# A change to a kernel

A Trainium2 kernel in Tile. Each change is traced through the code before it is run; then its result is given, and at the end why.

## The inputs

From the reference program:

~~~python
D_MODEL = 1024
BATCH = 1
SEQ = 512
DEPTH = 2
N_BRANCH = 4
BRANCH_WIDTH = 256
HEAD_DIM = 64
N_HEADS = BRANCH_WIDTH // HEAD_DIM
MLA_Q_RANK = 256
MLA_KV_RANK = 128
MLA_NOPE_DIM = 64
MLA_ROPE_DIM = 32
MLA_V_DIM = BRANCH_WIDTH // N_HEADS
ROPE_BASE = 10000.0
CONV_CH = BRANCH_WIDTH
CONV_WIDTH = 31
FORGET_BIAS_INIT = 3.0
Q_BLOCK = 128
N_GROUPS = 4
EXPERTS_PER_GROUP = 8
N_EXPERTS = N_GROUPS * EXPERTS_PER_GROUP
TOP_K = 2
EXPERT_FF = 256
ROW_BLOCK = 128
NORM_EPS = 1e-5
IN_SPLITS = (MLA_Q_RANK, MLA_KV_RANK, MLA_ROPE_DIM, 3 * BRANCH_WIDTH, 2 * CONV_CH, 3 * BRANCH_WIDTH, N_HEADS, N_BRANCH * D_MODEL)
N_IN = sum(IN_SPLITS)
kernel_name = 'hybrid_mla_stickbreak_conformer_fox_hiermoe'
~~~

The reference program's inputs, by name, type and shape:

~~~text
x: float32 [1, 512, 1024]
positions: int32 [1, 512]
w_in: float32 [2, 1024, 6564]
b_gate: float32 [2, 4096]
b_forget: float32 [2, 4]
mla_q_norm: float32 [2, 256]
mla_kv_norm: float32 [2, 128]
mla_w_uq: float32 [2, 256, 384]
mla_w_ukv: float32 [2, 128, 512]
conv_w: float32 [2, 31, 256]
conv_b: float32 [2, 256]
conv_ln_g: float32 [2, 256]
conv_ln_b: float32 [2, 256]
w_branch: float32 [2, 4, 256, 1024]
w_o: float32 [2, 1024, 1024]
ln1_g: float32 [2, 1024]
ln1_b: float32 [2, 1024]
w_router_group: float32 [2, 1024, 4]
b_router_group: float32 [2, 4]
w_router_expert: float32 [2, 1024, 32]
b_router_expert: float32 [2, 32]
w_exp_gate: float32 [2, 32, 1024, 256]
w_exp_up: float32 [2, 32, 1024, 256]
w_exp_down: float32 [2, 32, 256, 1024]
ln2_g: float32 [2, 1024]
ln2_b: float32 [2, 1024]
~~~

## The kernel

This version passes the check below. Parts that the changes do not touch are left out, as marked.

~~~python
from contextlib import ExitStack
import ml_dtypes
import numpy as np
import concourse.bass as bass
import concourse.tile as tile
from concourse import mybir
from concourse._compat import with_exitstack
F32 = mybir.dt.float32
F32R = mybir.dt.float32r
BF = mybir.dt.bfloat16
I32 = mybir.dt.int32
U32 = mybir.dt.uint32
AF = mybir.ActivationFunctionType
OP = mybir.AluOpType
# ... lines 15 to 18 left out
L = 2
S = 512
D = 1024
KD = D // 128
# ... lines 23 to 25 left out
NE = 32
SLOTS = 1024
CAP = 128
HALF = 64
LEAD, WIDE = 4, 4
UNITS = (NE - WIDE) // 2 + WIDE
OVER = 16
NO_ROW = 2048.0
BOUND = "offsets follow from counts of the router's choices, which add up to the number of slots"
C_ID, C_SUF, C_STRICT, C_STEP, C_PRE, C_MISC = 0, 128, 256, 384, 896, 928
# ... lines 36 to 46 left out
class Op:
    def __init__(self, f=None, h=None, l=None):
        self.f, self.h, self.l = f, h, l
# ... lines 50 to 52 left out
def consts_array():
# ... lines 54 to 75 left out
    key = np.where(e < LEAD, 2.0 ** 20 * (LEAD - e), 0) + NE - 1 - e
    c[:, C_KEY:C_KEY + NE] = key
    c[:NE, C_KEYC] = key
    c[:, C_WIN:C_WIN + 4] = CAP * np.arange(4)
    c[:, C_UNIT:C_UNIT + UNITS + OVER] = CAP * np.arange(UNITS + OVER)
# ... lines 81 to 89 left out
def mixer_moe_kernel(ctx: ExitStack, tc: tile.TileContext, a, out, dbg=None):
    nc = tc.nc
    PE, ACT, DVE, POOL, SP = nc.tensor, nc.scalar, nc.vector, nc.gpsimd, nc.sync
    consts = ctx.enter_context(tc.tile_pool(name="consts", bufs=1))
    small = ctx.enter_context(tc.tile_pool(name="small", bufs=2))
# ... lines 95 to 101 stand in the diff
    FILL, ROPE_AT = "kqag", 5
    ONACT, DVE_STATS = (), ((0,), (3,))
    HOT = POOL
    assert UNITS + OVER <= C_ROW - C_UNIT
    order = mybir.DependencyInfo(mybir.DependencyClass.NoSync, mybir.DependencyReason.DATA)
    table = dict(pre=None, users=[])
    def act(out_, in_, func, **kw):
        inst = ACT.activation(out_, in_, func, **kw)
        if func not in (AF.Copy, AF.Identity, AF.Abs, AF.Square):
            if table["pre"] is not None:
                tc.add_manual_dep(inst.ins, table["pre"].ins.name, order, reason="activation table")
            table["users"].append(inst)
# ... lines 114 to 123 left out
    def mm(o, x, y, start, stop):
        if x.h is not None and y.h is not None:
# ... lines 126 to 130 left out
    def group(o, pairs):
        for i, (x, y) in enumerate(pairs):
# ... lines 133 to 140 left out
        return ps.tile([128, 512], F32, name="ps_" + tag, tag=tag, bufs=bufs)
    def ps_mm():
        return pbank("mm", 3)
    def ps_s():
        return pbank("s", 2)
    def ps_t():
        return pbank("t", 1)
    def ps_p():
        return pbank("p", 1)
# ... lines 150 to 170 stand in the diff
            self.todo, self.have, self.issued, self.limit, self.queue = [], [], 0, 1 << 30, SP
        def add(self, src):
            self.todo.append(src)
        def buffer(self):
            return self.pl.tile([128, self.width], F32, name=self.tag, tag=self.tag, bufs=self.bufs)
        def fill(self):
            while self.todo and len(self.have) < self.bufs - 1 and self.issued < self.limit:
                self.issued += 1
                src = self.todo.pop(0)
                if callable(src):
                    src = src()
                n = src.shape[-1]
                r = self.buffer()
                self.queue.dma_start(r[:, :n], src)
                self.have.append(r[:, :n])
        def get(self):
            self.fill()
            r = self.have.pop(0)
            self.fill()
            return r
    def split_chunk(pl, src, width, bufs):
        n = src.shape[-1]
        h = pl.tile([128, width], F32R, name="wh", tag="wh", bufs=bufs)
        l = pl.tile([128, width], F32R, name="wl", tag="wl", bufs=bufs)
        split(h[:, :n], l[:, :n], src)
        return h[:, :n], l[:, :n]
    def split_group(pl, raw, c):
        nk = raw.shape[-1] // c // 2
        hs = []
        for q in range(2):
            h, l = split_chunk(pl, raw[:, q * nk * c:(q + 1) * nk * c], GC, HLB)
            hs.append((h.rearrange("p (k c) -> p k c", c=c), l.rearrange("p (k c) -> p k c", c=c)))
        return lambda k, c0, c1: Op(h=hs[k // nk][0][:, k % nk, c0:c1], l=hs[k // nk][1][:, k % nk, c0:c1])
    def weave(main, *fillers):
        done = [0] * len(fillers)
        for i, f in enumerate(main):
# ... lines 207 to 232 left out
    raws.limit = 1
# ... lines 234 to 243 left out
    raws.limit = 1 << 30
# ... lines 245 to 249 left out
    bfc = consts.tile([128, 5, 128], BF, name="bfc")
    SP.dma_start(bfc, a["consts_bf"])
    id_b, caus_b, diag_b, pre_b = (bfc[:, j] for j in range(4))
    suf_r = consts.tile([128, 128], F32R, name="suf_r")
    act(suf_r, neg_suf, AF.Copy)
    ones_b = consts.tile([128, 128], BF, name="ones_b")
# ... lines 256 to 261 left out
    x1_dram = dram.tile([S, D], F32, name="x1_dram")
# ... lines 263 to 265 left out
    def mixer(l, wpool_, wts, raws, xpool, xh, xl, par, ready):
        X = Op(h=xh, l=xl)
# ... lines 268 to 322 left out
        def pv(py, hh, kt, v, h, t, first, last):
            PE.matmul(py[hh * 64:hh * 64 + 64, kt * 128:], v_get(v, kt, h), t, start=first, stop=last,
                      skip_group_check=True)
# ... lines 326 to 348 left out
        class sticks:
            def __init__(self, v):
                self.v, self.items = v, [(h, kt) for h in range(4) for kt in (3, 2, 1, 0)]
                self.pz, self.e, self.hl, self.at, self.acc, self.py = {}, {}, {}, {}, {}, {}
# ... lines 353 to 531 left out
        def ev_sbk(c, p):
            sbl.append(ap.tile([128, S], F32R, name="sbl", tag="u", bufs=UB))
# ... lines 534 to 681 left out
        class projection:
            def __init__(self, evac, c=256, widths=(128, 128)):
                self.evac, self.c, self.widths, self.w = evac, c, widths, []
# ... lines 685 to 718 left out
        at = max(at_k + 6, 10)
# ... lines 720 to 722 left out
        at = max(at + 1, at_q + 6)
# ... lines 724 to 727 left out
        with tc.manual_schedule():
            use_table("natural_log_exp_and_others")
            table["pre"] = None
            for i in range(max(20, at)):
                z, u = divmod(i, 4)
                first, loads = [], mid[i]
# ... lines 734 to 783 left out
        R = routing(rp)
        xsrc = a["x"] if l == 0 else x_dram
        r = []
        for t in range(4):
            r.append(rp.tile([128, D], F32, name="r", bufs=4))
# ... lines 789 to 797 left out
        wf = rp.tile([128, KD, 36], F32, name="wf")
        ws = rp.tile([128, 2, 36], F32, name="ws")
        st, mv, pw, pc, pl, xt = {}, {}, {}, {}, {}, {}
        def evac(t, hf, p):
            rv = r[t][:, hf * 512:(hf + 1) * 512]
            DVE.scalar_tensor_tensor(rv, rv, ALPHA, p, op0=OP.mult, op1=OP.add)
            if hf == 0:
                st[t] = small.tile([128, 2, 6], F32, name="st", bufs=4)
# ... lines 806 to 811 left out
        def normalize(t):
            evac(t, 1, pw.pop(t))
            m = mv[t] = small.tile([128, 4], F32, name="mv", bufs=4)
            DVE.bn_aggr(m[:, 0:2], st[t])
# ... lines 816 to 818 left out
        def columns(t):
            pc[t] = [ps_y(), ps_mm()] if t % 2 else [ps_s(), ps_s()]
            for k in range(KD):
                PE.transpose(pc[t][k // 4][:, k % 4 * 128:k % 4 * 128 + 128], r[t][:, k * 128:(k + 1) * 128], ident)
        def scaled(t):
            xt[t] = rp.tile([128, KD, 128], F32, name="xt", bufs=2)
            for k in range(KD):
                pk, gk, bk = (pc[t][k // 4][:, k % 4 * 128:k % 4 * 128 + 128], par[:, P_L1G + k:P_L1G + k + 1],
                              par[:, P_L1B + k:P_L1B + k + 1])
                if t == 3 and k < 4:
                    DVE.tensor_scalar(xt[t][:, k], pk, gk, bk, op0=OP.mult, op1=OP.add)
                else:
                    act(xt[t][:, k], pk, AF.Identity, scale=gk, bias=bk)
        def router(t):
            pl[t] = ps_t()
            for k in range(KD):
                PE.matmul(pl[t][:, :36], xt[t][:, k], wr[:, k], start=k == 0, stop=k == KD - 1)
        def logits(t):
            DVE.tensor_tensor(R.lg[:, t, :36], pl[t][:, :36], br, op=OP.add)
        def affine(t, eng=POOL, queue=POOL):
            eng.tensor_tensor(r[t], r[t], lng, op=OP.mult)
            eng.tensor_tensor(r[t], r[t], lnb, op=OP.add)
            queue.dma_start(x1_dram[t * 128:(t + 1) * 128], r[t])
        def fold_norm():
            for q, at in ((1, P_L1B), (0, P_L1G)):
                DVE.tensor_tensor(wf, wr, bc(par[:, at:at + KD, None], [128, KD, 36]), op=OP.mult)
                DVE.tensor_reduce(ws[:, q], wf.rearrange("p k n -> p n k"), axis=AX.X, op=OP.add)
        def fold_sums():
            p = ps_p()
            PE.matmul(p[:, :72], ones_n, ws.rearrange("p q n -> p (q n)"), start=True, stop=True)
            DVE.tensor_copy(ws[:, 0], p[:, :36])
            DVE.tensor_tensor(ws[:, 1], br, p[:, 36:72], op=OP.subtract)
# ... lines 851 to 865 stand in the diff
            act(m[:, 2:3], m[:, 1:2], AF.Sqrt, bias=eps_t)
            DVE.reciprocal(m[:, 2:3], m[:, 2:3])
        def raw_logits(t):
            lg = R.lg[:, t, :36]
            DVE.scalar_tensor_tensor(lg, ws[:, 0], mv[t][:, 0:1], pl[t][:, :36], op0=OP.mult, op1=OP.add)
            DVE.scalar_tensor_tensor(lg, lg, mv[t][:, 2:3], ws[:, 1], op0=OP.mult, op1=OP.add)
        def raw_affine(t):
            m, lo, hi = mv[t], slice(0, 512), slice(512, 1024)
            DVE.scalar_tensor_tensor(m[:, 3:4], m[:, 0:1], -1.0, m[:, 2:3], op0=OP.mult, op1=OP.mult)
            DVE.scalar_tensor_tensor(r[t][:, lo], r[t][:, lo], m[:, 0:1], lng[:, lo], op0=OP.subtract, op1=OP.mult)
            DVE.scalar_tensor_tensor(r[t][:, lo], r[t][:, lo], m[:, 2:3], lnb[:, lo], op0=OP.mult, op1=OP.add)
# ... lines 877 to 883 stand in the diff
        for q in range(2):
            raw = raws.get()
            for c in range(2):
                wo.append(wo_chunk(wts, HLB, raw[:, c * 1024:(c + 1) * 1024]))
        for t in range(4):
            evac(t, 0, po[t])
        project(0, 0, KD)
        normalize(0)
        fold_norm()
        project(1, 0, KD)
# ... lines 894 to 901 left out
        project(2, 4, KD)
        router(0)
# ... lines 904 to 906 left out
        logits(0)
        R.choose(0)
        columns(2)
        affine(2)
        scaled(2)
# ... lines 912 to 931 stand in the diff
            for c in range(2):
                for j in range(2):
# ... lines 934 to 955 stand in the diff
    def bc(x, shape):
        return x.to_broadcast(shape)
    class routing:
        def __init__(self, rp):
            U = lambda name, shape, dt=F32: rp.tile([128] + list(shape), dt, name=name)
            T = lambda name, shape, dt=F32: small.tile([128] + list(shape), dt, name=name, bufs=1)
            self.lg = T("lg", [4, 40])
            DVE.memset(self.lg[:, :, 36:], NEG)
            self.g8, self.e8 = T("g8", [4, 8]), T("e8", [4, 8])
            self.gi, self.ei = U("gi", [4, 8], U32), U("ei", [4, 8], U32)
            self.gsel, self.ml = U("gsel", [4, 4]), U("ml", [2, NE])
# ... lines 967 to 972 stand in the diff
            for t in ts:
                DVE.max(self.g8[:, t], lg[:, t, 32:])
            for t in ts:
                DVE.max_index(self.gi[:, t], self.g8[:, t], lg[:, t, 32:])
            for t in ts:
                DVE.tensor_tensor(self.gsel[:, t], num4, bc(self.gi[:, t, 0:1], [128, 4]), op=OP.not_equal)
            for t in ts:
                DVE.scalar_tensor_tensor(self.ml[:, t % 2].rearrange("p (g j) -> p g j", j=8),
                                         bc(self.gsel[:, t, :, None], [128, 4, 8]), NEG,
                                         lg[:, t, :32].rearrange("p (g j) -> p g j", j=8), op0=OP.mult, op1=OP.add)
            for t in ts:
                DVE.max(self.e8[:, t], self.ml[:, t % 2])
            for t in ts:
                DVE.max_index(self.ei[:, t], self.e8[:, t], self.ml[:, t % 2])
            n, w = len(ts), slice(ts[0], ts[-1] + 1)
            for dst, op in ((self.oo, OP.is_equal), (self.lt, OP.is_gt)):
                DVE.tensor_tensor(dst[:, :, w], bc(num32[:, None, None], [128, 2, n, NE]),
                                  bc(self.ei[:, w, 0:2, None], [128, n, 2, NE]).rearrange("p t q e -> p q t e"), op=op)
            for q, src in enumerate((self.oo, self.lt)):
                DVE.tensor_tensor(self.ob[:, q, w], src[:, 0, w], src[:, 1, w], op=OP.add)
        def count(self, t):
            ob = self.ob[:, 0, t]
            if t == 0:
                self.pr = ps_p()
            prv = self.pr[:, :128].rearrange("p (t e) -> p t e", e=NE)
            PE.matmul(prv[:, t], pre_b, ob, start=t == 0, stop=False, skip_group_check=True)
# ... lines 999 to 1004 stand in the diff
            pc = self.pc = ps_y()[:, :128]
            for t in range(4):
                PE.matmul(pc[:32], self.ob[:, 0, t], ones_b, start=t == 0, stop=t == 3)
        def slots(self, rp, scratch):
            T = lambda name, shape, dt=F32: rp.tile([128] + list(shape), dt, name=name)
            num8 = cst[:, C_MISC + 4:C_MISC + 12]
            tokid = cst[:, C_MISC + 56:C_MISC + 64].rearrange("p (w t) -> p w t", t=4)
# ... lines 1012 to 1018 stand in the diff
            PE.matmul(pst[:, 32:64], cnb[:32], ident[:32, :32], start=True, stop=True)
            prod = scratch[:, :8 * NE].rearrange("p (q t e) -> p q t e", t=4, e=NE)
            DVE.tensor_tensor(prod, self.oo, bc(prv[:, None], [128, 2, 4, NE]), op=OP.mult)
            slot = T("slot", [2, 4])
            DVE.tensor_reduce(slot, prod, axis=AX.X, op=OP.add)
            hi = T("hi", [2, 4, 1])
            DVE.tensor_scalar(hi[:, :, :, 0], slot, 63.5, TO_128, op0=OP.subtract, op1=OP.add)
            low = T("low", [2, 4])
            DVE.scalar_tensor_tensor(low, hi[:, :, :, 0], TO_128, slot, op0=OP.subtract, op1=OP.subtract)
            hone = T("hone", [2, 4, 8])
            DVE.scalar_tensor_tensor(hone.rearrange("p q t h -> p (q t) h"),
                                     bc(hi.rearrange("p q t o -> p (q t) o"), [128, 8, 8]), TO_128,
                                     bc(num8[:, None, :], [128, 8, 8]), op0=OP.subtract, op1=OP.is_equal)
            hval = T("hval", [2, 4, 2, 8], BF)
# ... lines 1033 to 1039 stand in the diff
                    for w in range(2):
                        PE.matmul(pt_[:, :8], rone[:, q, t], hval[:, q, t, w], start=q + t + w == 0,
                                  stop=q + t + w == 5)
            toki = small.tile([128, 8], I32, name="toki")
            DVE.tensor_copy(toki, pt_[:, :8])
            self.pst = pst
            self.prs = self.ep.tile([128, 4, NE], F32, name="prs", bufs=1)
            ACT.copy(self.prs, prv)
            self.oos = self.ep.tile([128, 2, 4, NE], BF, name="oos", bufs=1)
            DVE.tensor_copy(self.oos, self.oo)
            return toki
        def plan(self):
            T = lambda name, n: self.kp.tile([128, n], F32, name=name, bufs=1)
            tb, c = self.tb, self.cnb[:NE, 0:1]
            off_r, cnt_r = tb[:NE, 0], tb[:NE, 1]
            io = cst[:NE, C_MISC + 16:C_MISC + 48]
            col = T("plan", 16)[:NE]
            rank, full, cap, base, off, exc, nwin, ovw, end, ecol = (col[:, j:j + 1] for j in range(10))
            vb = col[:, 10:11]
            rows = col[:, 11:14]
            m32 = T("m32", NE)[:NE]
            key = T("key", NE)[:NE]
            keyc = T("keyc", 1)[:NE]
# ... lines 1063 to 1065 left out
            DVE.tensor_reduce(rank, m32, axis=AX.X, op=OP.add)
            perm = T("perm", NE)[:NE]
            DVE.tensor_scalar(perm, io, rank, None, op0=OP.is_equal)
            DVE.tensor_tensor(m32, cnt_r, neg_suf[:NE, :NE], op=OP.mult)
            DVE.tensor_reduce(off, m32, axis=AX.X, op=OP.add)
            DVE.scalar_tensor_tensor(off, off, -1.0, c, op0=OP.mult, op1=OP.subtract)
            DVE.tensor_scalar(base, rank, float(LEAD), 0.0, op0=OP.subtract, op1=OP.max)
            DVE.tensor_scalar(full, base, float(WIDE), float(HALF), op0=OP.min, op1=OP.mult)
            DVE.scalar_tensor_tensor(base, rank, float(HALF), full, op0=OP.mult, op1=OP.add)
            DVE.tensor_scalar(cap, rank, float(LEAD), float(HALF), op0=OP.is_ge, op1=OP.mult)
            DVE.tensor_scalar(full, rank, float(LEAD + WIDE), None, op0=OP.is_lt)
            DVE.tensor_tensor(cap, cap, full, op=OP.mult)
            DVE.tensor_scalar(cap, cap, float(HALF), None, op0=OP.add)
            DVE.tensor_tensor(exc, c, cap, op=OP.subtract)
            w4 = T("w4", 4)[:NE]
            DVE.tensor_scalar(w4, cst[:NE, C_WIN:C_WIN + 4], exc, None, op0=OP.is_lt)
            DVE.tensor_reduce(nwin, w4, axis=AX.X, op=OP.add)
            DVE.tensor_copy(ecol, cst[:NE, C_MISC + 56:C_MISC + 57])
            p = ps_t()
            PE.matmul(p[:NE, 128:129], cst[:NE, C_PRE:C_PRE + NE], nwin, start=True, stop=True)
            PE.matmul(p[0:1, 0:NE], ecol, perm, start=True, stop=True)
# ... lines 1087 to 1092 stand in the diff
            DVE.tensor_scalar(s2, io[:, :OVER], end, None, op0=OP.is_lt)
            DVE.tensor_tensor(sel, sel, s2, op=OP.mult)
            DVE.tensor_tensor(rows[:, 1:2], off, cap, op=OP.add)
            DVE.scalar_tensor_tensor(vb, ovw, -float(CAP), rows[:, 1:2], op0=OP.mult, op1=OP.add)
            DVE.tensor_tensor(rows[:, 0:1], base, off, op=OP.subtract)
            DVE.tensor_tensor(rows[:, 2:3], cap, base, op=OP.add)
            DVE.scalar_tensor_tensor(rows[:, 2:3], ovw, float(CAP), rows[:, 2:3], op0=OP.mult, op1=OP.subtract)
            DVE.tensor_scalar(rows[:, 2:3], rows[:, 2:3], float(UNITS * CAP), None, op0=OP.add)
            dg = self.kp.tile([128, 3, NE], F32, name="dg", bufs=1)[:NE]
            for k in range(3):
                DVE.tensor_scalar(dg[:, k], ident[:NE, :NE], rows[:, k:k + 1], -1.0, op0=OP.mult, op1=OP.mult)
            p = ps_t()
            PE.matmul(p[0:1, 0:OVER], ecol, sel, start=True, stop=True)
# ... lines 1106 to 1121 stand in the diff
            DVE.tensor_tensor(o, o, row(2), op=OP.mult)
            DVE.tensor_tensor(q, self.prs, row(0), op=OP.add)
            DVE.tensor_tensor(o, o, q, op=OP.add)
            prod = T("rowp", [2, 4, NE])
            DVE.tensor_tensor(prod, self.oos, bc(o[:, None], [128, 2, 4, NE]), op=OP.mult)
            row8 = T("row8", [2, 4])
            DVE.tensor_reduce(row8, prod, axis=AX.X, op=OP.add)
            n = UNITS + OVER
            hi, low = T("rhi", [8, 1]), T("rlow", [8])
            r8 = row8.rearrange("p q t -> p (q t)")
            DVE.tensor_scalar(hi[:, :, 0], r8, 63.5, TO_128, op0=OP.subtract, op1=OP.add)
            DVE.scalar_tensor_tensor(low, hi[:, :, 0], TO_128, r8, op0=OP.subtract, op1=OP.subtract)
            hone = T("rhone", [8, n], BF)
            DVE.scalar_tensor_tensor(hone, bc(hi, [128, 8, n]), TO_128,
                                     bc(cst[:, None, C_UNIT:C_UNIT + n], [128, 8, n]), op0=OP.subtract, op1=OP.is_equal)
            hv = T("rhv", [2, 8, n], BF)
            DVE.tensor_tensor(hv[:, 0], hone, bc(cst[:, C_ROW:C_ROW + 8, None], [128, 8, n]), op=OP.mult)
            DVE.tensor_scalar(hv[:, 1], hone, cst[:, C_ROW + 8:C_ROW + 9], None, op0=OP.mult)
            one = T("rone2", [8, 128], BF)
            p = ps_t()
            for j in range(8):
                DVE.tensor_scalar(one[:, j], bfc[:, 4], low[:, j:j + 1], 0.0, op0=OP.add, op1=OP.is_equal)
                for w in range(2):
                    PE.matmul(p[:, :n], one[:, j], hv[:, w, j], start=j + w == 0, stop=j + w == 8)
            rowi = self.kp.tile([128, n], I32, name="rowi")
            DVE.tensor_scalar(rowi, p[:, :n], -1.0, NO_ROW, op0=OP.mult, op1=OP.add)
            self.rowi = rowi
        def weigh(self):
            tb = self.tb = self.kp.tile([128, 2, NE], F32, name="tb", bufs=1)
            DVE.tensor_copy(tb, self.pst[:, :64].rearrange("p (q e) -> p q e", e=NE))
            self.ge = self.kp.tile([128, 4, 4], F32, name="ge", bufs=1)
            self.d2 = self.kp.tile([128, 4, 1], F32, name="d2", bufs=1)
            DVE.tensor_tensor(self.ge, self.lg[:, :, 32:36], bc(self.g8[:, :, 0:1], [128, 4, 4]), op=OP.subtract)
            DVE.tensor_tensor(self.d2, self.e8[:, :, 1:2], self.e8[:, :, 0:1], op=OP.subtract)
        def weigh_exp(self):
            ACT.preload_act_table_set("exp_and_others")
            table.update(pre=None, users=[])
            act(self.ge, self.ge, AF.Exp)
            act(self.d2, self.d2, AF.Exp)
            ACT.preload_act_table_set("silu_and_others")
            table.update(users=[])
    def moe(l, R, toki, manual, epool, ring, est, gs):
        regs = R.regs
# ... lines 1165 to 1171 stand in the diff
        st = {}
        nxt = []
        w1 = small.tile([128, 4, 1], F32, name="w1")
        w2 = small.tile([128, 4, 1], F32, name="w2")
# ... lines 1176 to 1178 left out
        def at(j, engines):
            return val(j, engines, NE - 1)
        units = [(r, r + 1) for r in range(0, LEAD, 2)]
        pairs = [(r, r + 1) for r in range(LEAD + WIDE, NE, 2)]
        for i in range(WIDE):
            units += [(LEAD + i,)] + pairs[i * len(pairs) // WIDE:(i + 1) * len(pairs) // WIDE]
        wide = lambda u: len(units[u]) == 1
        row0 = lambda r: r * HALF + HALF * min(max(r - LEAD, 0), WIDE)
        def expert(r, what, c):
            if r < LEAD:
                return a[what][l, r, :, c * 2048:(c + 1) * 2048]
            def f():
                e = val(slice(r, r + 1), (ENG.SP,), NE - 1)
                return a[what][l][bass.ds(e, 1), :, c * 2048:(c + 1) * 2048].rearrange("o p c -> p (o c)")
            return f
        for i, u in enumerate(units):
            if i >= LEAD // 2:
# ... lines 1196 to 1213 stand in the diff
                off = val(slice(NE + r, NE + r + 1), (eng,), SLOTS)
                op(xw[:, :, j * HALF:(j + 1) * HALF], xs[:, :, bass.ds(off + plus if plus else off, HALF)])
            st[u] = dict(X=xw)
        def gemm(u, c):
            s_ = st[u]
            if c == 0:
                s_["p"] = ps_mm()
                s_["w"] = []
            if c % 2 == 0:
                s_["w"] = [est.get().rearrange("p (k n) -> p k n", n=512) for r in units[u]]
            for k in (2 * c, 2 * c + 1):
                for h, w in zip(halves(u), s_["w"]):
                    PE.matmul(s_["p"][h], s_["X"][:, k, h], w[:, k % 4], start=k == 0, stop=k == KD - 1,
                              skip_group_check=True)
        def hidden(key):
            s_ = st[key]
            p = s_["p"]
            sg = xb.tile([128, 256], F32, name="sg", tag="sg", bufs=2)
            act(sg, p[:, :256], AF.Silu)
            DVE.tensor_tensor(sg, sg, p[:, 256:512], op=OP.mult)
            s_["sg"] = sg
        def hidden_t(key):
            s_ = st[key]
            pt = ps_t()
            for c in range(2):
                PE.transpose(pt[:, c * 128:(c + 1) * 128], s_["sg"][:, c * 128:(c + 1) * 128], ident)
            ht = xb.tile([128, 2, 128], F32, name="ht", tag="ht", bufs=2)
            act(ht, pt[:, :256].rearrange("p (c n) -> p c n", n=128), AF.Copy)
            s_["ht"] = ht
        def evict(ob, hf, p):
            if hf:
                DVE.tensor_copy(ob[:, 512:], p)
            else:
                table["last"] = ACT.activation(ob[:, :512], p, AF.Copy)
        def scatter(ob, idx):
            POOL.indirect_dma_start(out=ys_dram[:, :], out_offset=bass.IndirectOffsetOnAxis(ap=idx, axis=0),
                                    in_=ob, in_offset=None, bounds_check=SLOTS - 1, oob_is_err=False)
        def down(u):
            s_ = st.pop(u)
            ws = [est.get().rearrange("p (c n) -> p c n", n=D) for r in units[u]]
            ob = xb.tile([128, D], F32, name="ob", tag="ob", bufs=2)
            for hf in range(2):
                p = ps_s()
                for c in range(2):
                    for h, w in zip(halves(u), ws):
                        PE.matmul(p[h], s_["ht"][:, c, h], w[:, c, hf * 512:(hf + 1) * 512], start=c == 0, stop=c == 1,
                                  skip_group_check=True)
                evict(ob, hf, p)
            i = row0(units[u][0]) // CAP
            scatter(ob, R.rowi[:, i:i + 1])
        def weigh():
            gsum = small.tile([128, 4, 1], F32, name="gsum", bufs=1)
            DVE.tensor_reduce(gsum[:, :, 0], R.ge, axis=AX.X, op=OP.add)
            DVE.tensor_scalar(w1, R.d2, 1.0, None, op0=OP.add)
            DVE.tensor_tensor(w1, w1, gsum, op=OP.mult)
            DVE.reciprocal(w1, w1)
            DVE.tensor_tensor(w2, R.d2, w1, op=OP.mult)
        x1, ln = [], []
        def last_loads(name):
            if name == "nxt" and l + 1 == L:
                return
            dst = ring.last([128, 2, D], name)
            if name == "x1":
                t = len(x1)
                x1.append(dst)
                SP.dma_start(dst, x1_dram[t * 256:(t + 1) * 256].rearrange("(t p) d -> p t d", p=128))
            elif name == "ln":
                ln.append(dst)
                SP.dma_start(dst[:, 0], a["ln2_g"][l:l + 1].to_broadcast([128, D]))
                SP.dma_start(dst[:, 1], a["ln2_b"][l:l + 1].to_broadcast([128, D]))
            else:
                dst = dst.rearrange("p a d -> p (a d)")
                SP.dma_start(dst, mixer_weights(l + 1)[len(nxt)])
                nxt.append(dst)
        gs += [xb.tile([128, D], F32, name="g", tag="ob", bufs=2) for j in range(2)] + gs[:2]
        def gather(j):
# ... lines 1290 to 1303 stand in the diff
                    PE.transpose(p[:, k * 128:(k + 1) * 128], gs[j][:, (hf * 4 + k) * 128:(hf * 4 + k + 1) * 128],
# ... lines 1305 to 1324 stand in the diff
                if u + 1 < UNITS:
                    gemm(u + 1, c)
                if c == 1:
                    hidden_t(u)
            if u + 1 < UNITS:
                hidden(u + 1)
            down(u)
            for name in (LOADS_END if l + 1 == L else LOADS).get(UNITS - u, ()):
# ... lines 1333 to 1336 left out
        nv = nc.values_load(regs[0:1, 2 * NE + 2 * OVER:2 * NE + 2 * OVER + 1], min_val=0, max_val=OVER,
                            skip_runtime_bounds_check_because=BOUND)
        with tc.For_i(0, nv, 1) as j:
            v = val(bass.ds(j + 2 * NE + OVER, 1), (ENG.DVE,), SLOTS)
            ev = val(bass.ds(j + 2 * NE, 1), (ENG.SP,), NE - 1)
            xw = xa.tile([128, KD, CAP], F32, name="xw", tag="xw", bufs=2)
            DVE.tensor_copy(xw, xs[:, :, bass.ds(v, CAP)])
            oi = xb.tile([128, 1], I32, name="oi")
            DVE.tensor_copy(oi, R.rowi[:, bass.ds(j + UNITS, 1)])
            p = ps_mm()
            for c in range(4):
                w = xa.tile([128, 2, 512], F32, name="ow", tag="xw", bufs=2)
                SP.dma_start(w.rearrange("p k n -> p (k n)"),
                             a["w_gu"][l][bass.ds(ev, 1), :, c * 1024:(c + 1) * 1024].rearrange("o p c -> p (o c)"))
                for k in range(2):
                    PE.matmul(p, xw[:, 2 * c + k], w[:, k], start=c + k == 0, stop=c + k == 4)
            st["o"] = dict(p=p)
            hidden("o")
            hidden_t("o")
            ht = st.pop("o")["ht"]
            po = [ps_s(), ps_s()]
            for c in range(2):
                w = xa.tile([128, D], F32, name="ow", tag="xw", bufs=2)
                SP.dma_start(w, a["w_dn"][l][bass.ds(ev, 1), :, c * D:(c + 1) * D].rearrange("o p c -> p (o c)"))
                for hf in range(2):
                    PE.matmul(po[hf], ht[:, c], w[:, hf * 512:(hf + 1) * 512], start=c == 0, stop=c == 1)
            ob = xb.tile([128, D], F32, name="ob", tag="ob", bufs=2)
# ... lines 1364 to 1369 left out
    def combine(l, dst, w1, w2, xp, ln, nxt, ring, epool):
# ... lines 1371 to 1375 left out
        def add(t, q):
            DVE.scalar_tensor_tensor(x2[t], yt[t][:, q], (w1, w2)[q][:, t], x2[t], op0=OP.mult, op1=OP.add)
        def stats(t):
# ... lines 1379 to 1385 left out
            st = small.tile([128, 2, 6], F32, name="st", bufs=4)
# ... lines 1387 to 1419 left out
        with tc.manual_schedule():
# ... lines 1421 to 1427 left out
            if not last:
# ... lines 1429 to 1434 left out
                X = Op(h=dst[1], l=dst[2])
# ... lines 1436 to 1479 left out
def layout(inp):
# ... lines 1481 to 1510 left out
    kp = lambda v: v.reshape(L, NE, KD, 128, 256).transpose(0, 1, 3, 2, 4)
# ... lines 1512 to 1545 left out
~~~

## The check

Each version is built for the chip and then run in the instruction-level simulator with its race detector on. The run must end, and the outputs must be finite and agree with the reference within bounds. A version can fail by a data race, a semaphore race, a deadlock, NaN or inf, wrong values, a read of memory that it has not written, or a refusal by the build. The simulator fills memory that was never written with NaN and refuses most reads of bytes that still belong to an earlier tile. Tile gives a tile its slot at its first write; tiles of one tag take their slots in the order in which the code first writes them, while other ready work may be reordered; a deadlock over slots is found when the kernel is built.

## Change 1, to the kernel above

~~~diff
--- before.py
+++ after.py
@@ -95,7 +95,7 @@
     ps = ctx.enter_context(tc.tile_pool(name="ps", bufs=2, space=PSUM))
     dram = ctx.enter_context(tc.tile_pool(name="dram", bufs=1, space=DRAM))
     MR, HLB, UB = 2, 4, 28
-    ER, ER2 = 11, 4
+    ER, ER2 = 9, 4
     N_T0 = 42
     LOADS = {4: ("x1",), 3: ("x1", "nxt"), 2: ("nxt", "ln")}
     LOADS_END = {4: ("x1",), 3: ("x1",), 2: ("ln",)}
@@ -150,21 +150,18 @@
     def ps_y():
         return pbank("y", 1)
     class Ring:
-        def __init__(self, first, n):
-            self.parts, self.at = [(first, n)], 0
-        def more(self, pl, n):
-            assert self.at <= self.parts[0][1]
-            self.parts.append((pl, n))
+        def __init__(self):
+            self.cycle, self.at, self.bufs = [], 0, {}
+        def more(self, pl, tag, n):
+            self.cycle += [(pl, tag)] * n
+            self.bufs[tag] = n
         def last(self, shape, name):
-            pl, n = self.parts[0]
-            return pl.tile(shape, F32, name=name, tag="er0", bufs=n)
+            return self.one(self.cycle[0], shape, name)
+        def one(self, part, shape, name):
+            return part[0].tile(shape, F32, name=name, tag=part[1], bufs=self.bufs[part[1]])
         def tile(self, shape, name):
-            at = self.at % sum(n for _, n in self.parts)
-            self.at += 1
-            for i, (pl, n) in enumerate(self.parts):
-                if at < n:
-                    return pl.tile(shape, F32, name=name, tag="er%d" % i, bufs=n)
-                at -= n
+            self.at = self.at % len(self.cycle) + 1
+            return self.one(self.cycle[self.at - 1], shape, name)
     class Stream:
         def __init__(self, pl, tag, bufs, width):
             self.pl, self.tag, self.bufs, self.width = pl, tag, bufs, width
@@ -851,15 +848,16 @@
         def raw_columns(t, hf):
             if hf == 0:
                 xt[t] = rp.tile([128, KD, 128], F32, name="xt", bufs=2)
-            p = ps_mm() if hf else ps_y()
+                pc[t] = [ps_y(), ps_mm()]
+            p = pc[t][hf]
             for k in range(4):
                 PE.transpose(p[:, k * 128:k * 128 + 128], r[t][:, (hf * 4 + k) * 128:(hf * 4 + k + 1) * 128], ident)
             act(xt[t][:, hf * 4:hf * 4 + 4], p.rearrange("p (k c) -> p k c", c=128), AF.Copy)
         def raw_router(t, hf):
             if hf == 0:
-                pl[t] = ps_s()
+                pl[t] = pl[t - 1][:, 64:]
             for k in range(hf * 4, hf * 4 + 4):
-                PE.matmul(pl[t][:, :36], xt[t][:, k], wf[:, k], start=k == 0, stop=k == KD - 1)
+                PE.matmul(pl[t][:, :36], xt[t][:, k], wf[:, k], start=k == 0, stop=k == KD - 1, skip_group_check=True)
         def raw_stats(t):
             m = mv[t] = small.tile([128, 4], F32, name="mv", bufs=4)
             DVE.bn_aggr(m[:, 0:2], st[t])
@@ -877,7 +875,18 @@
             act(r[t][:, hi], r[t][:, hi], AF.Identity, scale=m[:, 2:3], bias=m[:, 3:4])
             POOL.tensor_tensor(r[t][:, hi], r[t][:, hi], lng[:, hi], op=OP.mult)
             POOL.tensor_tensor(r[t][:, hi], r[t][:, hi], lnb[:, hi], op=OP.add)
-            SP.dma_start(x1_dram[t * 128:(t + 1) * 128], r[t])
+            POOL.dma_start(x1_dram[t * 128:(t + 1) * 128], r[t])
+        def lead(t):
+            m = small.tile([128, LEAD, 1], F32, name="lm", bufs=2)
+            DVE.scalar_tensor_tensor(m[:, :, 0], R.rank(t), 1.0, R.ob[:, 0, t, :LEAD], op0=OP.add, op1=OP.mult)
+            one = R.ep.tile([128, LEAD, HALF], F32, name="lone", bufs=2)
+            DVE.tensor_tensor(one, bc(bfc[:, 4, None, 1:HALF + 1], [128, LEAD, HALF]), bc(m, [128, LEAD, HALF]),
+                              op=OP.is_equal)
+            if t == 0:
+                R.lead.extend((ps_s(), ps_s(), ps_mm(), ps_mm()))
+            for k in range(KD):
+                PE.matmul(R.lead[k // 2][:, k % 2 * 256:k % 2 * 256 + 256], r[t][:, k * 128:(k + 1) * 128],
+                          one.rearrange("p e j -> p (e j)"), start=t + k % 2 == 0, stop=t == 3, skip_group_check=True)
         manual = tc.manual_schedule()
         manual.__enter__()
         wo = []
@@ -912,20 +921,19 @@
         router(1)
         raw_columns(3, 0)
         project(3, 4, KD)
-        logits(1)
-        R.choose(1)
+        router(2)
         R.count(0)
-        R.count(1)
         for p in (fpool, ypool, mpool):
             close(p)
         epool, ep = pool("est", "right")
         R.ep = ep
-        ring = Ring(ep, ER)
-        est = Stream(ep, "er", ER + ER2 - 1, 2048)
+        ring = Ring()
+        ring.more(ep, "er0", ER)
+        est = Stream(ep, "er", ER + ER2 + 1, 2048)
         est.buffer = lambda: ring.tile([128, 2048], "er")
         gs = []
         for n in range(2):
-            g = ring.tile([128, 2, D], "g")
+            g = ep.tile([128, 2, D], F32, name="g", tag="er2", bufs=2)
             DVE.memset(g[:, 0, :1], 0.0)
             gs += [g[:, 0], g[:, 1]]
         for e in range(0, LEAD, 2):
@@ -934,22 +942,31 @@
                     est.add(a["w_gu"][l, e + j, :, c * 2048:(c + 1) * 2048])
         for j in range(2):
             est.add(a["w_dn"][l, j])
+        for j in range(2, 4):
+            est.add(a["w_dn"][l, j])
         est.queue = SP
-        est.limit = ER - 2
+        est.limit = ER
         est.fill()
         evac(3, 1, pw.pop(3))
         raw_stats(3)
-        router(2)
+        raw_router(3, 0)
         raw_columns(3, 1)
-        raw_router(3, 0)
         raw_router(3, 1)
+        logits(1)
+        logits(2)
+        R.choose(1, 2)
+        R.count(1)
+        R.count(2)
+        lead(0)
+        raw_logits(3)
+        R.choose(3)
         raw_affine(3)
-        logits(2)
-        raw_logits(3)
-        R.choose(2, 3)
-        R.count(2)
         R.count(3)
+        R.totals()
+        lead(1)
+        lead(2)
         toki = R.slots(rp, lng)
+        lead(3)
         for p in (rpool, wpool_):
             close(p)
         return R, toki, manual, epool, ring, est, gs
@@ -967,6 +984,9 @@
             self.oo, self.lt, self.ob = U("oo", [2, 4, NE], BF), U("lt", [2, 4, NE], BF), U("ob", [2, 4, NE], BF)
             self.regs = T("regs", [100], I32)[:1]
             DVE.memset(self.regs, 0)
+            self.lead = []
+        def rank(self, t):
+            return self.pr[:, 128 + t * LEAD:128 + (t + 1) * LEAD]
         def choose(self, *ts):
             num4, num32 = cst[:, C_MISC + 12:C_MISC + 16], cst[:, C_MISC + 16:C_MISC + 48]
             lg = self.lg
@@ -999,6 +1019,9 @@
             if t < 3:
                 PE.matmul(prv[:, t + 1:], ones_b, bc(ob[:, None], [128, 3 - t, NE]), start=False, stop=False,
                           skip_group_check=True)
+                PE.matmul(self.pr[:, 128 + (t + 1) * LEAD:128 + 4 * LEAD].rearrange("p (t e) -> p t e", e=LEAD), ones_b,
+                          bc(ob[:, None, :LEAD], [128, 3 - t, LEAD]), start=False, stop=False, skip_group_check=True)
+            PE.matmul(self.rank(t), pre_b, ob[:, :LEAD], start=False, stop=False, skip_group_check=True)
             PE.matmul(prv, ones_b, bc(self.ob[:, 1, t, None], [128, 4, NE]), start=False, stop=t == 3,
                       skip_group_check=True)
         def totals(self):
@@ -1012,7 +1035,6 @@
             io = bfc[:, 4]
             prv = self.pr[:, :128].rearrange("p (t e) -> p t e", e=NE)
             cnb = self.cnb = small.tile([128, 128], F32, name="cnb", bufs=1)
-            self.totals()
             ACT.copy(cnb[:32], self.pc[:32])
             pst = ps_t()
             PE.matmul(pst[:, 0:32], cnb[:32], cst[:32, C_PRE:C_PRE + 32], start=True, stop=True)
@@ -1033,7 +1055,7 @@
             for w in range(2):
                 HOT.tensor_tensor(hval[:, :, :, w], hone, bc(tokid[:, w, None, :, None], [128, 2, 4, 8]), op=OP.mult)
             rone = T("rone", [2, 4, 128], BF)
-            pt_ = ps_mm()
+            pt_ = ps_y()
             for q in range(2):
                 for t in range(4):
                     DVE.tensor_scalar(rone[:, q, t], io, low[:, q, t:t + 1], 0.0, op0=OP.add, op1=OP.is_equal)
@@ -1087,6 +1109,10 @@
             PE.matmul(p[0:1, NE:2 * NE], off, perm, start=True, stop=True)
             DVE.tensor_copy(self.regs[:, 0:2 * NE], p[0:1, 0:2 * NE])
             DVE.tensor_copy(ovw, p[:NE, 128:129])
+            self.parts = io, ecol, nwin, ovw, end, off, cap, base, vb, rows
+        def left_over(self):
+            io, ecol, nwin, ovw, end, off, cap, base, vb, rows = self.parts
+            T = lambda name, n: self.kp.tile([128, n], F32, name=name, bufs=1)
             DVE.tensor_tensor(end, ovw, nwin, op=OP.add)
             sel, s2 = T("sel", OVER)[:NE], T("sel2", OVER)[:NE]
             DVE.tensor_scalar(sel, io[:, :OVER], ovw, None, op0=OP.is_ge)
@@ -1106,16 +1132,15 @@
             PE.matmul(p[0:1, OVER:2 * OVER], vb, sel, start=True, stop=True)
             PE.matmul(p[0:1, 2 * OVER:2 * OVER + 1], nwin, one_c[:NE], start=True, stop=True)
             PE.matmul(p[:, 128:128 + 3 * NE], ones_n[:NE], dg.rearrange("p k e -> p (k e)"), start=True, stop=True)
-            self.ovp = p
-        def rows(self):
-            p = self.ovp
-            T = lambda name, shape, dt=F32: self.kp.tile([128] + list(shape), dt, name=name, bufs=1)
-            bt = T("bt", [3, NE])
-            ov = T("ov", [2 * OVER + 1])[:1]
+            bt = self.bt = self.kp.tile([128, 3, NE], F32, name="bt", bufs=1)
+            ov = self.kp.tile([128, 2 * OVER + 1], F32, name="ov", bufs=1)[:1]
             DVE.tensor_copy(bt, p[:, 128:128 + 3 * NE].rearrange("p (k e) -> p k e", e=NE))
             DVE.tensor_copy(ov, p[0:1, 0:2 * OVER + 1])
             DVE.tensor_tensor(ov[:, OVER:2 * OVER], ov[:, OVER:2 * OVER], cst[:1, C_UNIT:C_UNIT + OVER], op=OP.add)
             DVE.tensor_copy(self.regs[:, 2 * NE:2 * NE + 2 * OVER + 1], ov)
+        def rows(self):
+            T = lambda name, shape, dt=F32: self.kp.tile([128] + list(shape), dt, name=name, bufs=1)
+            bt = self.bt
             o, q = T("rowo", [4, NE]), T("rowq", [4, NE])
             row = lambda k: bc(bt[:, k:k + 1], [128, 4, NE])
             DVE.tensor_tensor(o, self.prs, row(1), op=OP.is_ge)
@@ -1165,7 +1190,7 @@
         spool, sp_ = pool("spool", "right")
         xs = sp_.tile([128, KD, SLOTS + CAP], F32, name="xs")
         ering, er2 = pool("est2")
-        ring.more(er2, ER2)
+        ring.more(er2, "er1", ER2)
         apool, xa = pool("xa")
         bpool, xb = pool("xb")
         R.kp = xb
@@ -1196,18 +1221,20 @@
                 for c in range(2):
                     for r in u:
                         est.add(expert(r, "w_gu", c))
-                for r in units[i - 1]:
+                for r in units[i - 1] if i > LEAD // 2 else ():
                     est.add(expert(r, "w_dn", 0))
         for r in units[-1]:
             est.add(expert(r, "w_dn", 0))
         def halves(u):
             return [slice(0, CAP)] if wide(u) else [slice(0, HALF), slice(HALF, CAP)]
-        def window(u, at0=None):
+        def lead_window(u):
             xw = xa.tile([128, KD, CAP], F32, name="xw", tag="xw", bufs=2)
-            if at0 is not None:
-                DVE.tensor_copy(xw[:, :, at0[1]], xs[:, :, at0[0]])
-                st[u] = dict(X=xw)
-                return
+            for b, p in enumerate(R.lead):
+                (DVE.tensor_copy if b % 2 else ACT.copy)(xw[:, 2 * b:2 * b + 2], p.rearrange("p (k n) -> p k n", k=2)[
+                    :, :, u * CAP:(u + 1) * CAP])
+            st[u] = dict(X=xw)
+        def window(u):
+            xw = xa.tile([128, KD, CAP], F32, name="xw", tag="xw", bufs=2)
             for j in range(2):
                 eng, op = ((ENG.DVE, DVE.tensor_copy), (ENG.Activation, ACT.copy))[j]
                 r, plus = (units[u][0], j * HALF) if wide(u) else (units[u][j], 0)
@@ -1290,14 +1317,7 @@
             POOL.indirect_dma_start(out=gs[j], out_offset=None, in_=x1_dram[:, :],
                                     in_offset=bass.IndirectOffsetOnAxis(ap=toki[:, j:j + 1], axis=0),
                                     bounds_check=S - 1, oob_is_err=False)
-        est.limit = LEAD * 2 + 2
-        est.fill()
-        for j in range(6):
-            gather(j)
-        R.weigh()
-        R.plan()
-        R.weigh_exp()
-        for j in range(8):
+        def turned(j):
             for hf in range(2):
                 p = (ps_p() if hf else ps_y()) if j % 2 else ps_s()
                 for k in range(4):
@@ -1305,20 +1325,54 @@
                                  ident)
                 (ACT.copy if hf or j in ONACT else DVE.tensor_copy)(xs[:, hf * 4:hf * 4 + 4, j * 128:(j + 1) * 128],
                                                                     p.rearrange("p (k c) -> p k c", c=128))
-            if j < 2:
-                gather(j + 6)
-            if j == 1:
-                POOL.memset(xs[:, :, SLOTS:], 0.0)
-                est.limit = 1 << 30
-                est.fill()
-        window(0)
-        window(1)
+        est.limit = LEAD * 3
+        est.fill()
+        est.bufs = ER + ER2 - 1
+        for j in range(6):
+            gather(j)
+        POOL.memset(xs[:, :, SLOTS:], 0.0)
+        lead_window(0)
+        lead_window(1)
+        R.weigh()
+        gemm(0, 0)
+        gemm(0, 1)
+        R.plan()
+        R.weigh_exp()
+        est.limit = 1 << 30
+        est.fill()
+        gemm(0, 2)
+        gemm(0, 3)
+        R.left_over()
+        hidden(0)
+        gemm(1, 0)
+        gemm(1, 1)
+        hidden_t(0)
         R.rows()
+        turned(0)
+        gather(6)
+        turned(1)
+        gather(7)
+        gemm(1, 2)
+        gemm(1, 3)
+        hidden(1)
+        turned(2)
+        turned(3)
+        hidden_t(1)
+        turned(4)
+        down(0)
+        turned(5)
+        down(1)
+        turned(6)
+        turned(7)
+        ring.more(R.ep, "er2", 2)
+        est.bufs += 2
+        window(2)
+        window(3)
         weigh()
         for c in range(4):
-            gemm(0, c)
-        hidden(0)
-        for u in range(UNITS):
+            gemm(2, c)
+        hidden(2)
+        for u in range(2, UNITS):
             if u + 2 < UNITS:
                 window(u + 2)
             for c in range(4):
~~~

### Trace

1. Hunks in order.
- `ER` 11 to 9.
- `Ring` becomes a list of (pool, tag) entries; `last` takes from `cycle[0]`.
- `raw_columns` fixes both banks at `hf == 0`; `pl[3]` becomes a view of `pl[2]`'s bank.
- `raw_affine`'s store moves to POOL. New `lead(t)` sums one-hot matmuls into two "s" and two "mm" banks.
- Order: `router(2)` and `count(0)` go ahead of `logits(1)`; `choose(1, 2)` and `choose(3)` are regrouped.
- `g` takes tag "er2", bufs 2. Stream sizes and limits change.
- `count` also writes columns 128 to 143 of `pr`; `totals` leaves `slots`; `pt_` moves to "y".
- `plan` splits into `plan` and `left_over`; `rows` reads `self.bt`.
- `lead_window` replaces the first two windows; the gather, turn and gemm prologue is interleaved.

2. Rank columns in `pr`. At t=0, `start=t == 0` on `prv[:, 0]` clears the bank's bits. Then `ones_b` overwrites rank(1..3) and `pre_b` overwrites rank(0). At t=1, `ones_b` adds to rank(2..3) and `pre_b` adds to rank(1). At t=3 only `pre_b` adds to rank(3). Each rank(t) is therefore final after `count(t)`. None gets `stop=True`, but the Trainium skill's PSUM page says the last flag has no observable effect on hardware and that hardware allows a synchronised read mid-group, and every matmul into `pr` has `skip_group_check=True`. `lead(0)` follows `count(0)`, and `lead(3)` follows `count(3)`. No NaN is read there.

3. Arithmetic of `lead`. m = (rank+1)·ob, compared with `bfc[:, 4]` entries 1 to 64. That row is an iota, since `rone` tests io + low == 0 with low = 128·hi − slot. Rank 0 hits column 0, rank 63 column 63, rank 64 nothing, and an unchosen token (m=0) nothing. `cap` is HALF = 64 for rank < LEAD, so the rest goes to overflow as before. The DVE instruction has one PSUM input, `R.rank(t)`, and one SBUF input, which is legal.

4. Lead banks. `start=t + k % 2 == 0` is true only at t=0 for even k, the first matmul into each bank; odd k finds clear bits and overwrites. Columns 0–255 and 256–511 are disjoint. `lead_window(u)` takes columns u·128 to u·128+127, experts 2u and 2u+1, 64 each, matching `halves`. Unmatched columns are zero, so they are finite. The `r[t]` read must be normalized: `affine(2)` and `raw_affine(3)` precede their leads; the affines of 0 and 1 are in lines not printed.

5. Bank budget while lead lives. Two "s" and two of three "mm" are held. `slots` now uses `ps_y` for `pt_`, after `ACT.copy(cnb[:32], self.pc[:32])` has emptied the earlier "y" tile. `gemm(0, 0)` takes the third "mm". `gemm(1, 0)` and the `ps_s` of `turned(0)` come after both lead windows. This adds up.

6. `pl[3]`. `raw_router(3, 0)` issues `start` in the bank of `pl[2]`. That clears bits, not data, and `router(2)` has already finished its sum in PE order. `logits(2)` reads columns 0–35, and `raw_logits(3)` reads 64–99. A PE write beside a DVE read of the same tensor's bank is ordered by the bank tracker.

7. Does `router(2)` deadlock on "t", which has one buffer? `pl[1]` is still to be read by `logits(1)`, later in the code. PE waits at `router(2)` for that read. DVE before `logits(1)` has the `g` memsets, `evac(3, 1, ...)` and `raw_stats(3)`. The evac needs `project(3, 4, KD)`, which PE issued earlier. DVE needs nothing PE issues after `router(2)`, so the wait graph has no cycle. It holds if each engine keeps its own order; only a global code order would stick.

8. `choose`. For ts=(1,2), `ml[:, t % 2]` uses halves 1 and 0, with w = 1:3 and n = 2. For (3), w = 3:4. Scratch `lng` is overwritten in `slots` after `raw_affine(3)`, its last printed reader.

9. Weight order. Printed adds: eight `w_gu` tiles, then four `w_dn`. Consumption is `gemm(0)` four, `gemm(1)` four, `down(0)` two, `down(1)` two. For i=2 the guard skips `w_dn`; i=3 adds unit 2's. The loop from u=2 does `gemm(3)` and then `down(2)`. The orders agree.

10. Ring slots. Nine go to er0, then three to er1 under limit 12. `est.bufs` = 12 allows 11 held, plus two in use, which is 13. After `down(1)`, 23 are issued and #13 to #23 are held at positions 12, 0..9. With "er2" added and `bufs` 14, the next `get` issues #24 and #25 at 10 and 11, pops #13, and issues #26 at position 12, the slot of #13, whose matmuls come later in the code. Is that a cycle? The DMA on SP waits for PE's use of #13, already loaded, whose other operand is `window(2)`. SP holds nothing PE needs first. The wait closes.

11. End of ring. The total is 12 + 12 + 72 = 96 tiles. After u=15 the remaining #89..#96 lie in er0 at 0..7, plus one `x1`: nine of nine. The next `x1` (and `nxt`) waits for `gemm(17)` to release. #96 is already issued, so PE can proceed and SP follows. No cycle.

12. "ob": `gs[4]` and `gs[5]` hold both buffers. `turned(4)` precedes `down(0)` and `turned(5)` precedes `down(1)`. "er2": `gs[0..3]` are last read in `turned(7)`, before `ring.more(R.ep, "er2", 2)`.

13. `left_over` unpacks every name it uses from `self.parts`; `dg`, `sel` and `s2` are made locally. `regs[0:2*NE]` is written in `plan` before the limit is lifted and `val` is called. `pst` is read in `weigh` before `plan` takes "t". `rowi` from `rows` precedes `down(0)`. Exp acts precede the silu preload, and `hidden(0)` follows it.

14. Space: 11 big tiles remain in `ep`; "lone" adds 2 KiB. The whole total cannot be formed.

15. Weighing: no wrong operand or unwritten read appears. The riskiest access is `router(2)` taking the single "t" bank ahead of `logits(1)`; it is closed by `evac(3, 1, pw.pop(3))` depending only on PE work already issued. Steps 10 and 11 carry the same kind of early claim. The forecast is a pass, with a slot deadlock at build as the main alternative.

Verdict before the run: it passes the check (chance of passing: 64 in 100).

### Result

The version passed the check. It also gave the right result on a Trainium2 chip.

## Why change 1 passed

A near version deadlocked:

~~~text
DeadlockException: Deadlock detected!
Tile regs_9041 (needed by I-9042, InstMemset from kernel.py::986) is waiting for a slot of tag 'regs' (without tag= or offset=, a tile's tag is its name) of pool 'small' (bufs=1); all of that tag's slots are held by regs_3473.
Tile ob_4276 (needed by I-4282, InstActivation from kernel.py::1274) is waiting for a slot of tag 'ob' (without tag= or offset=, a tile's tag is its name) of pool 'xb' (bufs=2); all of that tag's slots are held by g_3992, g_3993.
Tile ps_s_4309 (needed by I-4310, InstMatmult from kernel.py::1324) is waiting for a slot of tag 's' of pool 'ps' (bufs=2); all of that tag's slots are held by ps_s_4277, ps_s_4283.
[cut]
~~~

From that version to this one:

~~~diff
--- before.py
+++ after.py
@@ -1357,11 +1357,12 @@
         hidden(1)
         turned(2)
-        down(0)
         turned(3)
         hidden_t(1)
         turned(4)
+        down(0)
+        turned(5)
         down(1)
-        for j in range(5, 8):
-            turned(j)
+        turned(6)
+        turned(7)
         ring.more(R.ep, "er2", 2)
         est.bufs += 2
~~~

The narrowest place is the tag "ob" in pool "xb", with two buffers. `gs += [xb.tile([128, D], F32, name="g", tag="ob", bufs=2) for j in range(2)] + gs[:2]` makes `gs[4]` and `gs[5]`, which take both buffers when `gather(4)` and `gather(5)` write them, and whose only readers are `turned(4)` and `turned(5)`. Each `down` also needs an "ob" tile and two "s" banks.

Here `turned(4)` stands before `down(0)` and `turned(5)` before `down(1)`, so a buffer frees before each `evict` writes.

The near version ran `down(0)` after `turned(2)`. By the message, `ob_4276`, needed by activation I-4282, waits on `g_3992` and `g_3993`. `ps_s_4309`, needed by I-4310, waits on `ps_s_4277` and `ps_s_4283`, likely the two halves of `down(0)`. I-4310 is likely a transpose of `turned(4)`: `turned(3)` takes `ps_y()` and `ps_p()`, so the next "s" user is `turned(4)`. The halves wait for `evict`, which waits for the transposes: a cycle. The `regs_9041` line likely follows from it. Moving `turned(5)` alone was not run.

The deciding rule, in the message, is that a tile waits until a slot of its tag is released; the code supplies the cycle.

The trace in hindsight. The forecast was right. Step 12 decided it: it names both "ob" buffers and the two orderings the near version breaks, though step 15 ranks the single "t" bank as riskier. Recounted: 13 ring entries, then 15; 96 weight tiles; #89 to #96 at positions 0 to 7. The pass settles the slot doubts of steps 7, 10 and 11 for the build. Step 3's iota is inferred from `rone`, and step 4's affines of blocks 0 and 1 rest on left-out lines.

To carry over. When prologue work is interleaved and input tiles borrow the tag of later output tiles, check that each borrowed tile's last reader comes before the output that needs its slot, above all where that reader needs PSUM banks the output's matmuls already hold.
